# A change to a kernel

A Trainium2 kernel in raw Bass. Each change is traced through the code before it is run; then its result is given, and at the end why.

## The inputs

From the reference program:

~~~python
D_MODEL = 1024
BATCH = 1
SEQ = 512
DEPTH = 2
HEAD_DIM = 64
N_HEADS = D_MODEL // HEAD_DIM
N_KV_HEADS = 4
GRID_W = 64
NA_ROWS_MAX = 8
NA_COLS = 16
WINDOW = 128
BLOCK = 128
N_BUCKETS = 32
MAX_EXACT = 8
MAX_DISTANCE = 128
D_FF = 4 * D_MODEL
N_MIXERS = 2
N_A_LAYERS = (DEPTH + 1) // 2
N_B_LAYERS = DEPTH // 2
EPS = 1e-6
kernel_name = "hybrid_natten_swa_sqrelu_encoder"
_drawn_inputs = setup_inputs
def setup_inputs(seed: int = 0) -> dict:
    key = jax.random.key(seed)
    ks = jax.random.split(key, 14)
    f32 = jnp.float32
    D = D_MODEL
    kvd = N_KV_HEADS * HEAD_DIM
    res_scale = (2 * DEPTH) ** -0.5
    return {
        "x": jax.random.normal(ks[0], (BATCH, SEQ, D), f32),
        "mix_norm": 1.0 + 0.01 * jax.random.normal(ks[1], (DEPTH, D), f32),
        "mlp_norm": 1.0 + 0.01 * jax.random.normal(ks[2], (DEPTH, D), f32),
        "final_norm": 1.0 + 0.01 * jax.random.normal(ks[3], (D,), f32),
        "na_w_qkv": jax.random.normal(ks[4], (N_A_LAYERS, D, 3 * D), f32) * D ** -0.5,
        "na_rpb": 0.1 * jax.random.normal(ks[5], (N_A_LAYERS, N_HEADS, 2 * NA_ROWS_MAX - 1, 2 * NA_COLS - 1), f32),
        "na_w_o": jax.random.normal(ks[6], (N_A_LAYERS, D, D), f32) * D ** -0.5 * res_scale,
        "swa_w_qkv": jax.random.normal(ks[7], (N_B_LAYERS, D, D + 2 * kvd), f32) * D ** -0.5,
        "swa_sinks": 0.5 * jax.random.normal(ks[8], (N_B_LAYERS, N_HEADS), f32),
        "swa_w_o": jax.random.normal(ks[9], (N_B_LAYERS, D, D), f32) * D ** -0.5 * res_scale,
        "t5_rel_table": 0.1 * jax.random.normal(ks[10], (N_BUCKETS, N_HEADS), f32),
        "mlp_w_in": jax.random.normal(ks[11], (DEPTH, D, D_FF), f32) * D ** -0.5,
        "mlp_w_out": jax.random.normal(ks[12], (DEPTH, D_FF, D), f32) * D_FF ** -0.5 * res_scale,
    }
def setup_inputs(seed=0):
    import zlib
    import numpy as np
    out = dict(_drawn_inputs(seed))
    spreads = {}
    factors = {'mix_norm': 8.0,
     'mlp_norm': 6.749,
     'final_norm': 36.432,
     'na_rpb': 7.66,
     'swa_sinks': 8.0,
     't5_rel_table': 33.43}
    for name, (base, spread) in spreads.items():
        noise = np.random.default_rng([zlib.crc32(name.encode()), seed]).standard_normal(out[name].shape)
        drawn = base * np.exp(spread * noise) if base else spread * noise
        out[name] = __import__('jax').numpy.asarray(drawn.astype(out[name].dtype))
    for name, factor in factors.items():
        out[name] = (out[name] * factor).astype(out[name].dtype)
    return out
~~~

## The kernel

This version passes the check below. Parts that the changes do not touch are left out, as marked.

~~~python
import numpy as np
from contextlib import ExitStack
import concourse.bass as bass
from concourse import mybir
F32 = mybir.dt.float32
F32R = mybir.dt.float32r
ALU = mybir.AluOpType
ACT = mybir.ActivationFunctionType
P = 128
D, SEQ, FF = 1024, 512, 4096
HD, HEADS, KV = 64, 16, 4
TURN = 32
ROWS, COLS = 8, 64
NA_COLS = 16
KT = D // P
PAIRS = HEADS // 2
QT = SEQ // P
BLOCKS = 8
CHUNK = BLOCKS * P
# ... lines 20 to 27 left out
RPB_R, RPB_C = 2 * ROWS - 1, 2 * NA_COLS - 1
PITCH = 64
BIAS_RUN = (ROWS - 1) * PITCH + BIASC
SW_FIRST = [0, 4, 1, 2, 3, 5]
SW_BLOCKS = [(0, 2), (0, 3), (1, 3), (2, 2)]
# ... lines 33 to 37 left out
CH_SW, CH_SWO, CH_MLP1 = 96, 108, 116
CHUNKS = 180
GR_NA, GR_NAO, GR_MLP0, GR_SW, GR_SWO, GR_MLP1 = 0, 24, 32, 80, 92, 100
EARLY = 4
EARLY_BLOCKS = ([(g, k) for g in (0, 1) for k in range(4)]
                + [(g, k) for g in (0, 1) for k in (4, 5)] + [(0, 6), (1, 6), (2, 0), (3, 0)]
# ... lines 44 to 49 stand in the diff
TI_NA, TI_MLP0, TI_SW, TI_MLP1 = 0, 16, 48, 58
NORMS = 5
class At:
    def __init__(self, a, b=0, i=None):
        self.a, self.b, self.i = a, b, i
    def __add__(self, n):
        return At(self.a + n, self.b, self.i)
    def __mul__(self, n):
        return At(self.a * n, self.b * n, self.i)
    @property
    def v(self):
        return self.a if self.i is None or self.b == 0 else self.i * self.b + self.a
    @property
    def half(self):
        return At(self.a // 2, self.b // 2, self.i)
    @property
    def odd(self):
        return self.a % 2
def encoder(nc, xT, wstream, gains, rpb, sinks, rel_table, na_mask, onehot, out):
    t5_dram = nc.dram_tensor("t5_shifted", (QC, HEADS, T5_W), F32, kind="Internal").ap()
    rden_dram = nc.dram_tensor("inverse_sums", (2, TURN, P), F32, kind="Internal").ap()
    rpb_dram = nc.dram_tensor("rpb_reversed", (HEADS, RPB_R * PITCH), F32, kind="Internal").ap()
    with ExitStack() as ctx:
        def sb(name, shape, dt=F32):
            return ctx.enter_context(nc.sbuf_tensor(name, shape, dt))
        def sem(name):
            return ctx.enter_context(nc.semaphore(name))
        x = sb("x_res", [P, KT, SEQ])
        h_hi, h_lo = sb("h_hi", [P, KT, SEQ], F32R), sb("h_lo", [P, KT, SEQ], F32R)
        w_raw = sb("w_raw", [P, 2, CHUNK])
        w_hi, w_lo = sb("w_hi", [P, 2, CHUNK], F32R), sb("w_lo", [P, 2, CHUNK], F32R)
# ... lines 81 to 92 left out
        rpb_pad, rpb_in = sb("rpb_pad", [HEADS, RPB_R, PITCH]), sb("rpb_in", [HEADS, RPB_R, RPB_C])
# ... lines 94 to 96 left out
        scaled = sb("scaled", [P, 2, SEQ])
# ... lines 98 to 102 left out
        eps, one = sb("eps", [P, 1]), sb("one", [P, 1])
        sink, nsink = sb("sink", [P, HEADS]), sb("nsink", [P, HEADS])
        table = sb("table", [32, HEADS])
# ... lines 106 to 108 left out
        t5_row = vT[0:HEADS, :]
        last_std = sb("last_std", [P, 2, 2])
        sw_sink, sw_nsink = sb("sw_sink", [P, 2, 2]), sb("sw_nsink", [P, 2, 2])
        acc = [ctx.enter_context(nc.psum_tensor(f"acc{n}", [P, SEQ], F32)) for n in range(2)]
# ... lines 113 to 116 left out
        w_landed = [sem("w_landed0"), sem("w_landed1")]
        x_landed = [sem(f"x_landed{k}") for k in range(KT)]
        gain_landed, consts_landed, table_landed = sem("gain_landed"), sem("consts_landed"), sem("table_landed")
        rpb_landed, rpb_stored, t5_stored = sem("rpb_landed"), sem("rpb_stored"), sem("t5_stored")
        na_bias_landed = [sem("na_bias_landed0"), sem("na_bias_landed1")]
        t5_bias_landed = [sem("t5_bias_landed0"), sem("t5_bias_landed1")]
        y_stored, sinks_placed, rpb_reversed = sem("y_stored"), sem("sinks_placed"), sem("rpb_reversed")
        filled, pool_filled, ident_made = sem("filled"), sem("pool_filled"), sem("ident_made")
        t5_product, t5_cleared, t5_made = sem("t5_product"), sem("t5_cleared"), sem("t5_made")
        nsink_made = sem("nsink_made")
        w_hi_made, w_split, w_used = sem("w_hi_made"), sem("w_split"), sem("w_used")
        acc_taken = sem("acc_taken")
        early_done = sem("early_done")
        squared, tile_hi, tile_split = sem("squared"), sem("tile_hi"), sem("tile_split")
        x_prepared, h_split, sq_cleared = sem("x_prepared"), sem("h_split"), sem("sq_cleared")
        keys_doubled = sem("keys_doubled")
        idle_made, h_low, first_hi = sem("idle_made"), sem("h_low"), sem("first_hi")
        first_rstd_done, first_rstd_made = sem("first_rstd_done"), sem("first_rstd_made")
        stat_done, std_made, rstd_made = sem("stat_done"), sem("std_made"), sem("rstd_made")
        bias_made, logits_begun = sem("bias_made"), sem("logits_begun")
# ... lines 137 to 142 stand in the diff
        den_made, exp_made, na_first_logits = sem("den_made"), sem("exp_made"), sem("na_first_logits")
        o_shifted = sem("o_shifted")
        first_logits, first_queries_hi = sem("first_logits"), sem("first_queries_hi")
        o_hi_made, o_split = sem("o_hi_made"), sem("o_split")
        y_made = sem("y_made")
        last_rstd_done = sem("last_rstd_done")
# ... lines 149 to 154 left out
        def f32(ap):
            return ap.bitcast(F32)
# ... lines 157 to 168 left out
        def rpb_rows(heads, r):
            first = rpb_dram[heads, 1 + PITCH * r:]
            return bass.AP(first.tensor, first.offset, [[1, QC], [RPB_R * PITCH, 2], [1, BIAS_RUN]])
# ... lines 172 to 176 left out
        TOP, BOTTOM = slice(0, HD), slice(HD, P)
        na_probs = probs[:, 0:QT * ROWS * WC].rearrange("p (j n) -> p j n", j=QT)
        HEAD_ROWS = (TOP, BOTTOM)
        def q_stack(odd, hh):
            return (u_lo if hh else u_hi)[:, 8 + odd, :]
# ... lines 182 to 202 left out
        def sw_pt_part(t, n):
            first, blocks = SW_BLOCKS[n]
            first -= n // 2
            return sw_pt[:, t, first:first + blocks, :, n % 2, :].rearrange("p b h q -> p (b h) q")
        def sw_unit_by(p, n, by):
            return p + (n + by) // 4, (n + by) % 4
# ... lines 209 to 214 left out
        def _(sp):
            def load_weights(c, place=None):
                if c.a >= 2 or c.b:
                    sp.wait_ge(w_split, (c + -1).v)
                sp.dma_start(w_raw[:, c.odd, :], wstream[c.v if place is None else place]).then_inc(w_landed[c.odd], 16)
            def turn_inverse(p, g):
                sp.wait_ge(inv_turned, (p * 2 + (g + 1)).v)
                if p.a >= 1:
                    sp.wait_ge(o_summed, (p * 2 + (HEADS - 1 + g)).v)
# ... lines 224 to 265 left out
        def _(pool):
# ... lines 267 to 273 left out
            first = PITCH - NA_COLS - RPB_C
            nc.gpsimd.tensor_copy(rpb_pad[:, :, first:first + RPB_C], rpb_in[:, ::-1, ::-1]).then_inc(rpb_reversed, 1)
            pool.wait_ge(rpb_reversed, 1)
            pool.dma_start(rpb_dram, rpb_pad[:].rearrange("h r u -> h (r u)")).then_inc(rpb_stored, 16)
            def load_na_bias(pair):
                heads = bass.ds((pair * 2).v, 2)
                if pair.a >= 2 or pair.b:
                    pool.wait_ge(bias_made, (pair * 2 + -2).v)
                for r in range(ROWS):
                    pool.dma_start(bias[QC * r:QC * (r + 1), pair.odd, :, ROWS * PITCH - BIAS_RUN:],
                                   rpb_rows(heads, r)).then_inc(na_bias_landed[pair.odd], 16)
            def masked_bias(pair, g):
                if g == 0:
                    pool.wait_ge(na_bias_landed[pair.odd], ((pair.half + 1) * (16 * ROWS)).v)
                if pair.a >= 1 or pair.b:
                    pool.wait_ge(logits_made, (pair * 2 + (g - 1)).v)
                for i in range(4):
                    rows, j = bias_rows(pair.odd, i // 2), 2 * g + i % 2
# ... lines 292 to 295 left out
            def split_weights(c):
                pool.wait_ge(w_hi_made, c + 1)
                pool.wait_ge(w_split, c)
                nc.gpsimd.tensor_tensor(w_lo[:, c % 2, :], w_raw[:, c % 2, :], f32(w_hi[:, c % 2, :]),
                                        ALU.subtract).then_inc(w_split, 1)
            def load_t5_bias(pair):
                heads = bass.ds((pair * 2).v, 2)
                for a in range(P // QC):
# ... lines 304 to 309 stand in the diff
                nc.gpsimd.tensor_copy(sw_nsink[:, pair.odd, :], nsink[:, heads]).then_inc(sinks_placed, 1)
            pool.wait_ge(rpb_stored, 16)
            load_na_bias(At(0))
            pool.dma_start(sink[:], sinks.partition_broadcast(P)).then_inc(consts_landed, 16)
# ... lines 314 to 320 left out
            with pool.Fori(0, PAIRS // 2 - 1) as i:
                for n in range(1, 3):
                    pair = At(n, 2, i)
                    masked_bias(pair, 0)
                    load_na_bias(pair + 1)
                    masked_bias(pair, 1)
# ... lines 327 to 331 left out
            pool.wait_ge(bias_made, HEADS)
            pool.wait_ge(t5_stored, 16 * QC)
            pool.wait_ge(nsink_made, 1)
            for pair in range(2):
                load_t5_bias(At(pair))
                place_sinks(At(pair))
            split_weights(CH_MLP0 + 2)
            for kv in range(2):
                pool.wait_ge(tile_split, TI_SW + 2 * kv + 1)
                for hh in range(2):
# ... lines 342 to 347 stand in the diff
                    pool.wait_ge(probs_made, (pair * 4 + (UNITS_NA - 4)).v)
# ... lines 349 to 354 stand in the diff
            def product(dst, a, b, start, stop):
                nc.tensor.matmul(dst, a[0], b[0], start=start, stop=False)
                nc.tensor.matmul(dst, a[0], b[1], start=False, stop=False)
                return nc.tensor.matmul(dst, a[1], b[0], start=False, stop=stop)
            def h_tile(k):
                return h_hi[:, k, :], h_lo[:, k, :]
            def u_tile(k):
                return u_hi[:, k, :], u_lo[:, k, :]
            def part(c, g, tile, ks, k0=0, first=True, last=True, taken=False, bank=None, weights=None):
                hi, lo = weights or (w_hi[:, c.odd, :], w_lo[:, c.odd, :])
                bank = acc[g.odd][:] if bank is None else bank
                if ks[0] == 0:
                    pe.wait_ge(w_split, (c + 1).v)
                    if first and g.a >= 2 and not taken:
                        pe.wait_ge(acc_taken, (g + -1).v)
                for k in ks:
                    b = slice(k * P, (k + 1) * P)
                    ins = product(bank, (hi[:, b], lo[:, b]), tile(k0 + k),
                                  first and k == 0, last and k == BLOCKS - 1)
# ... lines 374 to 379 stand in the diff
                    (g, k), c, b = EARLY_BLOCKS[n], n // BLOCKS, slice(n % BLOCKS * P, (n % BLOCKS + 1) * P)
                    if n % BLOCKS == 0:
                        pe.wait_ge(w_split, ch + c + 1)
                    if k == 0 and g < 2:
                        pe.wait_ge(acc_taken, gr + g - 1)
                    if k == 0 and g == 2:
                        pe.wait_ge(logits_made, UNITS_NA + (4 * PAIRS if heads_before else 0))
                    if 2 * (k + 1) > heads:
                        heads = 2 * (k + 1)
                        pe.wait_ge(o_split, heads_before + heads)
                    bank = acc[g][:] if g < 2 else s_ps[:, g - 2, :]
                    odd = (ch + c) % 2
                    ins = product(bank, (w_hi[:, odd, b], w_lo[:, odd, b]), u_tile(k), k == 0, k == KT - 1)
                    if n % BLOCKS == BLOCKS - 1:
                        ins.then_inc(w_used, 1)
                    elif k == KT - 1:
                        ins.then_inc(early_done, 1)
# ... lines 397 to 408 left out
            def first_groups():
                for k in ALL:
                    pe.wait_ge(h_low, k + 1)
                    part(At(0), At(0), h_tile, [k])
                    if k == 1:
                        part(At(1), At(1), h_tile, [0])
                    if k == KT - 1:
                        first_statistics()
                    if k >= 1:
                        part(At(1), At(1), h_tile, [k])
# ... lines 419 to 422 left out
                part(At(2), At(2), h_tile, ALL, taken=True, bank=first_values, weights=(spare_hi, spare_lo))
# ... lines 424 to 475 left out
            def na_v_blocks(p, batch):
                if batch == 0:
                    pe.wait_ge(acc_taken, (p * 3 + (GR_NA + 3)).v)
# ... lines 479 to 484 left out
            def na_step(m, dense=True):
                p, c, g = m + -1, m * 3 + CH_NA, m * 3 + GR_NA
                def dense_part(n, first=0, last=KT):
                    if dense:
                        part(c + n, g + n, h_tile, ALL[first:last])
                    else:
                        start, stop = NA_EARLY[n]
                        early_part(CH_NAO, GR_NAO, 0, start + first, min(start + last, stop))
# ... lines 493 to 505 left out
            def output_projection(ch, gr, heads_before, start, with_table):
# ... lines 507 to 513 left out
                for n in range(2):
                    pe.wait_ge(acc_taken, gr + n + 1)
# ... lines 516 to 518 left out
            def last_group(split):
                pe.wait_ge(tile_split, split + HALF)
                for n, t in enumerate(half_tokens):
                    pe.wait_ge(acc_taken, LAST_G + n - 1)
                    bank = acc[1 - n][:, t]
                    for c in range(2):
                        if n == 0:
                            pe.wait_ge(w_split, CHUNKS - 1 + c)
# ... lines 527 to 540 left out
                    ins.then_inc(w_used, 1)
# ... lines 542 to 554 left out
            def mlp(ch, gr, ti, norm):
                for half in range(2):
                    c0, g0 = ch + 32 * half, gr + 24 * half
                    start = 0
                    if half == 0:
                        part_after_norm(At(c0), At(g0), norm)
                        part(At(c0 + 1), At(g0 + 1), h_tile, ALL)
                        start = 1
                    with pe.Fori(start, HALF // 2) as i:
                        for n in range(2):
                            part(At(c0 + n, 2, i), At(g0 + n, 2, i), h_tile, ALL)
                    split = ti + HALF * half
                    def down(n, i):
                        c, g = At(c0 + HALF + 2 * n, 4, i), At(g0 + HALF + n, 2, i)
                        pe.wait_ge(tile_split, split + BLOCKS)
                        part(c, g, u_tile, ALL, 0, True, False)
                        pe.wait_ge(tile_split, split + HALF - 2)
                        part(c + 1, g, u_tile, range(6), BLOCKS, False, True)
                        pe.wait_ge(tile_split, split + HALF)
                        part(c + 1, g, u_tile, range(6, BLOCKS), BLOCKS, False, True)
# ... lines 575 to 578 left out
                    if ends:
                        down(KT - 2, None)
                        last_group(split)
            def sw_scores(p, n):
                if n == 0:
# ... lines 584 to 589 stand in the diff
                    queries, keys = q_stack(p.odd, hh)[:, P * n:P * (n + 1)], slice(P * kb, P * (kb + nb))
                    nc.tensor.matmul(s_ps[:, hh, 0:nb * P], queries, k_stack_hi(p.odd, hh)[:, keys], start=True, stop=False)
                    ins = nc.tensor.matmul(s_ps[:, hh, 0:nb * P], queries, k_stack_lo(p.odd, hh)[:, keys], start=False,
                                           stop=True)
                ins.then_inc(scores_done, 1)
# ... lines 595 to 602 left out
            def sw_values(p, g):
                pe.wait_ge(pt_split, (sw_unit(p, 2 * g + 1) + 1).v)
                pe.wait_ge(o_summed, (p * 2 + (HEADS - 1 + g)).v)
# ... lines 606 to 617 left out
            def sw_v_blocks(kv):
                pe.wait_ge(acc_taken, GR_SW + 2 * kv + 3)
                if kv:
                    pe.wait_ge(v_split, UNITS_NA + 1)
                transpose_v([vT[:, b * P:(b + 1) * P] for b in range(QT)])
            def sw_step(m, before=True, last=None):
                p, c, g = m + -1, m + (CH_SW + 4), m + (GR_SW + 4)
                def dense_part(n):
# ... lines 626 to 647 stand in the diff
            pe.wait_ge(ident_made, 1)
            first_groups()
            na_step(At(1))
            with pe.Fori(0, 3) as i:
                for n in range(2):
                    na_step(At(2 + n, 2, i))
            na_step(At(8), dense=False)
            output_projection(CH_NAO, GR_NAO, 0, NA_EARLY[-1][1], True)
            mlp(CH_MLP0, GR_MLP0, TI_MLP0, 1)
            part_after_norm(At(CH_SW), At(GR_SW), 2)
            part(At(CH_SW + 1), At(GR_SW + 1), h_tile, ALL)
            part(At(CH_SW + 2), At(GR_SW + 2), h_tile, ALL)
            part(At(CH_SW + 3), At(GR_SW + 3), h_tile, range(4))
            sw_v_blocks(0)
# ... lines 662 to 670 stand in the diff
                for n in range(2):
                    sw_step(At(2 + n, 2, i))
            sw_step(At(6))
# ... lines 674 to 680 stand in the diff
        @block.scalar
        def _(act):
            def split_weights(c):
                if c.a >= 2:
                    act.wait_ge(w_used, (c + -1).v)
                act.wait_ge(w_landed[c.odd], ((c.half + 1) * 16).v)
                nc.scalar.copy(w_hi[:, c.odd, :], w_raw[:, c.odd, :]).then_inc(w_hi_made, 1)
            def prepare_x(n, k, landed):
# ... lines 689 to 693 left out
                if n < NORMS - 1:
                    nc.scalar.activation(h_hi[:, k.v, :], x[:, k.v, :], ACT.Copy, scale=gain_of(n, k))
# ... lines 696 to 720 left out
            def tile_high(g, e, dst, square=None, order=None):
                act.wait_ge(acc_taken, (g + 1).v)
                src = scaled[:, e.odd, :]
# ... lines 724 to 729 left out
            def queries_high(m):
                first = m.a == 0 and m.b == 0
                act.wait_ge(acc_taken, GR_SW + 2 if first else (m + (GR_SW + 5)).v)
                src = scaled[:, 1 if first else m.odd, :]
                nc.scalar.copy(q_stack(m.odd, 0)[TOP, :], src[TOP, :]).then_inc(first_queries_hi, 1)
                nc.scalar.copy(q_stack(m.odd, 1)[BOTTOM, :], src[BOTTOM, :]).then_inc(tile_hi, 1)
            def keys_high(kv):
                act.wait_ge(acc_taken, GR_SW + 3 * kv + 1)
# ... lines 738 to 803 left out
            def output_projection(ch, gr, norm):
                split_weights(At(ch + EARLY))
                for k in range(KT):
                    prepare_x(norm, At(k), lambda: act.wait_ge(acc_taken, gr + k + 1))
# ... lines 808 to 810 left out
            def last_squares():
                act.wait_ge(h_split, KT * NORMS - 2)
                for n, t in enumerate(half_tokens):
                    act.wait_ge(acc_taken, LAST_G + 1 + n)
# ... lines 815 to 822 left out
            def mlp(ch, gr, ti, sq, norm):
                for half in range(2):
# ... lines 825 to 838 left out
                    def down(n, i):
# ... lines 840 to 844 left out
                        if half == 1:
                            prepare_x(norm + 1, m, lambda: act.wait_ge(acc_taken, (g + 1).v))
# ... lines 847 to 857 left out
            def sw_exp(p, n, hh):
                g = n // 2
                if hh == 0:
                    act.wait_ge(first_logits, (p * 4 + (n + 1)).v)
                else:
                    act.wait_ge(logits_made, (sw_unit(p, n) + 1).v)
                ins = exponent(sw_probs(n, hh), g, 2 * hh + n % 2)
                if hh == 1:
                    ins.then_inc(probs_made, 1)
            def sw_sinks(p, g):
                if g == 0:
                    act.wait_ge(sinks_placed, (p + 1).v)
                for hh in range(2):
                    s = slice(2 * hh, 2 * hh + 2)
                    ins = nc.scalar.activation(esink[:, g, s], nmax[:, g, s], ACT.Exp, bias=sw_sink[:, p.odd, hh:hh + 1])
                ins.then_inc(esink_made, 1)
            def sw_pt_high(p, n):
                act.wait_ge(pt_done, (sw_unit(p, n) + 1).v)
                nc.scalar.copy(sw_pt_part(0, n), pt_ps[:, 0:2 * SW_BLOCKS[n][1], :]).then_inc(pt_hi_made, 1)
            def sw_o_high(p, g):
                act.wait_ge(o_summed, (p * 2 + (HEADS + g + 1)).v)
# ... lines 879 to 900 stand in the diff
            split_weights(At(0))
            act.wait_ge(gain_landed, 16)
            for k in range(KT):
                act.wait_ge(x_landed[k], 16)
                nc.scalar.activation(h_hi[:, k, :], x[:, k, :], ACT.Copy, scale=gain[:, k:k + 1]).then_inc(first_hi, 1)
# ... lines 906 to 911 left out
            na_step(At(1), before=False)
# ... lines 913 to 915 left out
            na_step(At(8), dense=False)
# ... lines 917 to 921 left out
            split_weights(At(CH_SW + 2))
            keys_high(0)
            split_weights(At(CH_SW + 3))
            queries_high(At(0))
            split_weights(At(CH_SW + 4))
            v_high(At(UNITS_NA), sw_v_hi[:, 0:4, :, :])
            split_weights(At(CH_SW + 5))
            keys_high(1)
            split_weights(At(CH_SW + 6))
            v_high(At(UNITS_NA + 1), sw_v_hi[:, 4:8, :, :])
            sw_step(At(1), before=False)
            with act.Fori(0, 3) as i:
                for n in range(2):
# ... lines 935 to 942 stand in the diff
        @block.vector
        def _(dve):
            def split_weights(c):
                dve.wait_ge(w_hi_made, (c + 1).v)
                nc.vector.tensor_tensor(w_lo[:, c.odd, :], w_raw[:, c.odd, :], f32(w_hi[:, c.odd, :]),
                                        ALU.subtract).then_inc(w_split, 1)
            def clear_squares(n):
                nc.vector.memset(sqsum[:], 0.0).then_inc(sq_cleared, 1)
            def finish_x(n, k):
                tile = k + KT * n
                dve.wait_ge(x_prepared, (tile + 1).v)
                if n < NORMS - 1:
                    nc.vector.scalar_tensor_tensor(out=h_lo[:, k.v, :], in0=x[:, k.v, :],
                                                   scalar=gain[:, bass.ds(tile.v, 1)], in1=f32(h_hi[:, k.v, :]),
                                                   op0=ALU.mult, op1=ALU.subtract).then_inc(h_low, 1)
# ... lines 958 to 966 left out
            def scale(c, g, dst, factor, op=ALU.mult, order=lambda t: t, bank=None):
                bank = acc[g.odd][:] if bank is None else bank
                dve.wait_ge(w_used, (c + 1).v)
                nc.vector.scalar_tensor_tensor(out=dst, in0=order(bank), scalar=factor,
                                               in1=order(rstd[:]), op0=op, op1=ALU.mult).then_inc(acc_taken, 1)
            def scale_tile(c, g, e, factor, op=ALU.mult):
                if e.a >= 2:
                    dve.wait_ge(tile_split, (e + -1).v)
                scale(c, g, scaled[:, e.odd, :], factor, op)
            def tile_low(e, dst, hi, order=(lambda t: t, lambda t: t)):
                dve.wait_ge(tile_hi, (e + 1).v)
                nc.vector.tensor_tensor(order[0](dst), order[1](scaled[:, e.odd, :]), order[0](f32(hi)),
                                        ALU.subtract).then_inc(tile_split, 1)
            def v_low(batch, hi, lo):
                dve.wait_ge(v_hi_made, (batch + 1).v)
                nc.vector.tensor_tensor(lo, misc_ps[:].rearrange("p n (h d) -> p n h d", h=2), f32(hi),
                                        ALU.subtract).then_inc(v_split, 1)
            def pt_low(unit, blocks):
                dve.wait_ge(pt_hi_made, (unit + 1).v)
                nc.vector.tensor_tensor(pt_lo[:, 0:blocks, :], pt_ps[:, 0:blocks, :], f32(pt_hi[:, 0:blocks, :]),
                                        ALU.subtract).then_inc(pt_split, 1)
# ... lines 988 to 1004 left out
            def na_o_low(p, g):
                unit = p * 2 + g
                dve.wait_ge(o_hi_made, (unit + 1).v)
                nc.vector.tensor_tensor(half_tiles(u_lo[:, p.v, :], g), o_t.rearrange("p j (r c) -> p j r c", c=QC),
                                        half_tiles(f32(u_hi[:, p.v, :]), g), ALU.subtract).then_inc(o_split, 1)
# ... lines 1010 to 1025 left out
            def first_low(k):
                dve.wait_ge(first_hi, k + 1)
                nc.vector.scalar_tensor_tensor(out=h_lo[:, k, :], in0=x[:, k, :], scalar=gain[:, k:k + 1],
                                               in1=f32(h_hi[:, k, :]), op0=ALU.mult, op1=ALU.subtract).then_inc(h_low, 1)
# ... lines 1030 to 1036 left out
            def first_tiles():
                dve.wait_ge(w_hi_made, 3)
                nc.vector.tensor_tensor(spare_lo, w_raw[:, 0, :], f32(spare_hi), ALU.subtract).then_inc(w_split, 1)
# ... lines 1040 to 1081 left out
            def add_to_x(c, g, k):
                dve.wait_ge(w_used, (c + 1).v)
                nc.vector.tensor_tensor(x[:, k.v, :], acc[g.odd][:], x[:, k.v, :], ALU.add).then_inc(acc_taken, 1)
            def add_early(ch, done_before, k):
                if k < EARLY - 1:
                    dve.wait_ge(early_done, done_before + k + 1)
                else:
                    dve.wait_ge(w_used, ch + EARLY)
                bank = acc[k][:] if k < 2 else s_ps[:, k - 2, :]
                nc.vector.tensor_tensor(x[:, k, :], bank, x[:, k, :], ALU.add).then_inc(acc_taken, 1)
# ... lines 1092 to 1107 left out
            def last_norm():
                def add(n):
                    t = half_tokens[n]
                    dve.wait_ge(w_used, CHUNKS - 1 + n)
                    nc.vector.tensor_tensor(x[:, KT - 1, t], acc[1 - n][:, t], x[:, KT - 1, t],
                                            ALU.add).then_inc(acc_taken, 1)
# ... lines 1114 to 1132 left out
            def mlp(ch, gr, ti, norm):
                for half in range(2):
# ... lines 1135 to 1143 left out
                    if half == 0:
                        hidden(At(0), split=False)
                        dve.wait_ge(w_split, c0 + 3)
# ... lines 1147 to 1172 left out
            def sw_logits(p, n):
                unit = sw_unit(p, n)
                dve.wait_ge(scores_done, (unit + 1).v)
                if n == 0:
                    dve.wait_ge(t5_bias_landed[p.odd], ((p.half + 1) * (16 * P // QC)).v)
                    dve.wait_ge(sinks_placed, (p + 1).v)
                dve.wait_ge(pt_done, (unit + -1).v)
                dve.sem_inc(logits_begun, 1)
                kb, nb = SW_BLOCKS[n]
                at = (kb - n + 1) * P
                for hh in range(2):
                    ins = logits(sw_probs(n, hh), s_ps[:, hh, 0:nb * P], bias[:, p.odd, hh, at:at + nb * P], sw_nsink[:, p.odd, hh:hh + 1],
                                 n // 2, 2 * hh + n % 2)
                    if hh == 0:
                        ins.then_inc(first_logits, 1)
                ins.then_inc(logits_made, 1)
            def sw_inverse(p, g):
                made = p * 4 + (HEADS + 2 * g)
                dve.wait_ge(esink_made, (p * 2 + (g + 1)).v)
                nc.vector.tensor_tensor(dens_of(rden, g), rsum[:, g, :], esink[:, g, :], ALU.add).then_inc(den_made, 1)
                dve.wait_ge(den_made, (made + 1).v)
                if p.b or p.a or g:
                    dve.wait_ge(inv_turned, (p * 2 + g).v)
                else:
                    dve.wait_ge(inv_cleared, 1)
                nc.vector.reciprocal(sw_inv[:, g, 0:QT], dens_of(rden, g)).then_inc(den_made, 1)
                dve.wait_ge(den_made, (made + 2).v)
                nc.vector.transpose(sw_turned[:, g, :], sw_inv[:, g, :]).then_inc(inv_turned, 1)
            def sw_pt_low(p, n):
                dve.wait_ge(pt_hi_made, (sw_unit(p, n) + 1).v)
                nc.vector.tensor_tensor(sw_pt_part(1, n), pt_ps[:, 0:2 * SW_BLOCKS[n][1], :], f32(sw_pt_part(0, n)),
                                        ALU.subtract).then_inc(pt_split, 1)
            def sw_normalise(p, g):
                dve.wait_ge(pv_done, (sw_unit(p, 2 * g + 1) + 1).v)
                dve.wait_ge(rden_landed[g], ((p + 1) * 32).v)
                if p.a or p.b:
                    dve.wait_ge(o_split, (p * 2 + (HEADS - 1 + g)).v)
                bank = flat(sw_bank(g)).rearrange("p (h n) -> p h n", h=2)
                for hh in range(2):
                    rows = HEAD_ROWS[hh]
                    ins = nc.vector.tensor_tensor(sw_o[g][rows, :], bank[rows, hh, :], sw_rden[rows, g, :], ALU.mult)
                ins.then_inc(o_summed, 1)
            def sw_o_low(p, g):
                dve.wait_ge(o_hi_made, (p * 2 + (HEADS + g + 1)).v)
                nc.vector.tensor_tensor(half_blocks(u_lo[:, p.v, :], g), sw_o[g], half_blocks(f32(u_hi[:, p.v, :]), g),
                                        ALU.subtract).then_inc(o_split, 1)
            def scale_first_queries():
                scale_tile(At(CH_SW + 1), At(GR_SW + 1), At(TI_SW + 1), HD ** -0.5)
            def scale_queries(m):
                scale_tile(m + (CH_SW + 4), m + (GR_SW + 4), m + (TI_SW + 2), HD ** -0.5)
# ... lines 1223 to 1229 stand in the diff
                        dve.wait_ge(tile_hi, TI_SW + 2 if first else (m + (TI_SW + 3)).v)
                    own, other = HEAD_ROWS[hh], HEAD_ROWS[1 - hh]
                    ins = nc.vector.tensor_tensor(q_stack(m.odd, hh)[other, :], src[own, :],
                                                  f32(q_stack(m.odd, hh)[own, :]), ALU.subtract)
                ins.then_inc(tile_split, 1)
            def keys_low(kv):
                dve.wait_ge(tile_hi, TI_SW + 2 * kv + 1)
                for hh in range(2):
                    own = HEAD_ROWS[hh]
                    ins = nc.vector.tensor_tensor(k_stack_lo(kv, hh)[own, :], scaled[own, 0, :],
                                                  f32(k_stack_hi(kv, hh)[own, :]), ALU.subtract)
# ... lines 1241 to 1271 stand in the diff
            dve.wait_ge(filled, 1)
            nc.vector.tensor_copy(idle_a[:], ones[:]).then_inc(idle_made, 1)
            nc.vector.tensor_copy(idle_b[:].rearrange("p (a b) -> p a b", a=QT),
                                  ones[:, None, :].to_broadcast([P, QT, P])).then_inc(idle_made, 1)
# ... lines 1276 to 1289 left out
            na_step(At(1), before=False)
# ... lines 1291 to 1293 left out
            na_step(At(8), dense=False)
# ... lines 1295 to 1301 left out
            nc.vector.tensor_copy(t5_row[:, P - 1:P - 1 + RELS], flat(misc_ps[:])[0:HEADS, 0:RELS]).then_inc(t5_made, 1)
# ... lines 1303 to 1306 left out
            scale_tile(At(CH_SW), At(GR_SW), At(TI_SW), 1.0)
            split_weights(At(CH_SW + 2))
            keys_low(0)
            scale_first_queries()
            split_weights(At(CH_SW + 3))
            queries_low(At(0))
            dve.wait_ge(t5_stored, 16 * QC)
            scale(At(CH_SW + 2), At(GR_SW + 2), vT[:, :], 1.0)
            split_weights(At(CH_SW + 4))
            v_low(At(UNITS_NA), sw_v_hi[:, 0:4, :, :], sw_v_lo[:, 0:4, :, :])
            scale_tile(At(CH_SW + 3), At(GR_SW + 3), At(TI_SW + 2), 1.0)
            split_weights(At(CH_SW + 5))
            keys_low(1)
            dve.wait_ge(vt_done, UNITS_NA + 1)
            scale(At(CH_SW + 4), At(GR_SW + 4), vT[:, :], 1.0)
            sw_logits(At(0), 0)
            v_low(At(UNITS_NA + 1), sw_v_hi[:, 4:8, :, :], sw_v_lo[:, 4:8, :, :])
            sw_step(At(1), before=False)
            with dve.Fori(0, 3) as i:
# ... lines 1326 to 1335 stand in the diff
            sw_o_low(At(7), 1)
            output_projection(CH_SWO, GR_SWO, 3)
            mlp(CH_MLP1, GR_MLP1, TI_MLP1, 3)
def blocks_of(w):
    k, m = w.shape
    t = w.reshape(k // P, P, m // P, P).transpose(2, 0, 1, 3).reshape(-1, BLOCKS, P, P)
    return t.transpose(0, 2, 1, 3).reshape(-1, P, CHUNK)
def projection_blocks(w):
    t = w.reshape(KT, P, KT, P).transpose(2, 0, 1, 3)
    early = np.stack([t[g, k] for g, k in EARLY_BLOCKS]).reshape(EARLY, BLOCKS, P, P)
# ... lines 1346 to 1368 left out
def kernel(x, mix_norm, mlp_norm, final_norm, na_w_qkv, na_rpb, na_w_o, swa_w_qkv, swa_sinks, swa_w_o,
# ... lines 1370 to 1376 left out
    sw_q = sw[:, :D].reshape(D, HEADS, HD)[:, heads].reshape(D, D)
# ... lines 1378 to 1409 left out
~~~

## The check

Each version is built for the chip and then run in the instruction-level simulator with its race detector on. The run must end, and the outputs must be finite and agree with the reference within bounds. A version can fail by a data race, a semaphore race, a deadlock, NaN or inf, wrong values, a read of memory that it has not written, or a refusal by the build. The simulator fills memory that was never written with NaN and refuses most reads of bytes that still belong to an earlier tile.

## Change 1, to the kernel above

~~~diff
--- before.py
+++ after.py
@@ -44,6 +44,7 @@
                 + [(g, k) for k in range(1, 5) for g in (2, 3)]
                 + [(g, k) for k in (5, 6) for g in (2, 3)] + [(g, 7) for g in range(EARLY)])
 LAST_OUT = 24
+SW_PRODUCTS = (14, 17, 19, 22, 24, 0, 3, 7, 10, 14)
 NA_EARLY = [(0, 8), (8, 14), (14, 20)]
 SPLIT_AFTER = {0: 5, 2: 6, 4: 7, 6: 8, 7: 9}
 UNITS_NA = 2 * PAIRS
@@ -137,6 +138,7 @@
         scores_done, logits_made, probs_made = sem("scores_done"), sem("logits_made"), sem("probs_made")
         pt_done, pt_hi_made, pt_split, pv_done = sem("pt_done"), sem("pt_hi_made"), sem("pt_split"), sem("pv_done")
         o_added, o_summed, esink_made = sem("o_added"), sem("o_summed"), sem("esink_made")
+        first_queries_lo = sem("first_queries_lo")
         inv_cleared, inv_turned = sem("inv_cleared"), sem("inv_turned")
         rden_stored, rden_landed = ([sem(f"{n}{g}") for g in range(2)] for n in ("rden_stored", "rden_landed"))
         vt_done, v_hi_made, v_split = sem("vt_done"), sem("v_hi_made"), sem("v_split")
@@ -304,6 +306,13 @@
                     at = P - QC - QC * a
                     pool.dma_start(bias[QC * a:QC * (a + 1), pair.odd, :, 0:BAND], t5_dram[:, heads, at:at + BAND]
                                    ).then_inc(t5_bias_landed[pair.odd], 16)
+            def queries_low(m):
+                own, other = HEAD_ROWS
+                pool.wait_ge(first_queries_hi, (m + 1).v)
+                pool.wait_ge(sinks_placed, (m + 1).v)
+                nc.gpsimd.tensor_tensor(q_stack(m.odd, 0)[other, :], scaled[own, m.odd, :], f32(q_stack(m.odd, 0)[own, :]),
+                                        ALU.subtract).then_inc(first_queries_lo, 1)
+                pool.wait_ge(first_queries_lo, m.v)
             def place_sinks(pair):
                 heads = bass.ds((pair * 2).v, 2)
                 nc.gpsimd.tensor_copy(sw_sink[:, pair.odd, :], sink[:, heads])
@@ -342,6 +351,7 @@
                     nc.gpsimd.tensor_copy(k_stack_lo(kv, hh)[HEAD_ROWS[1 - hh], :],
                                           f32(k_stack_lo(kv, hh)[HEAD_ROWS[hh], :])).then_inc(keys_doubled, 1)
                     pool.wait_ge(keys_doubled, 2 * kv + hh + 1)
+            queries_low(At(1))
             with pool.Fori(1, PAIRS // 2) as i:
                 for n in range(2):
                     pair = At(n, 2, i)
@@ -349,6 +359,7 @@
                     pool.wait_ge(esink_made, (pair * 2 + -2).v)
                     load_t5_bias(pair)
                     place_sinks(pair)
+                    queries_low(pair)
             split_weights(CH_MLP1 + 2)
         @block.tensor
         def _(pe):
@@ -374,6 +385,16 @@
                 if ks[-1] == BLOCKS - 1:
                     ins.then_inc(w_used, 1)
             ALL = range(BLOCKS)
+            def part_products(c, g, start, stop):
+                if start == 0:
+                    pe.wait_ge(w_split, (c + 1).v)
+                    pe.wait_ge(acc_taken, (g + -1).v)
+                for i in range(start, stop):
+                    k, (w, h) = i // 3, ((w_hi, h_hi), (w_hi, h_lo), (w_lo, h_hi))[i % 3]
+                    ins = nc.tensor.matmul(acc[g.odd][:], w[:, c.odd, k * P:(k + 1) * P], h[:, k, :], start=i == 0,
+                                           stop=i == 3 * BLOCKS - 1)
+                if stop == 3 * BLOCKS:
+                    ins.then_inc(w_used, 1)
             def early_part(ch, gr, heads_before, start, stop):
                 heads = 0
                 for n in range(start, stop):
@@ -584,6 +605,8 @@
                     first = p.a == 0 and p.b == 0
                     pe.wait_ge(tile_split, TI_SW + 2 if first else (p + (TI_SW + 3)).v)
                     pe.wait_ge(keys_doubled, 2 if first else 4)
+                    if not first:
+                        pe.wait_ge(first_queries_lo, p.v)
                 pe.wait_ge(logits_made, sw_unit(p, n).v)
                 kb, nb = SW_BLOCKS[n]
                 for hh in range(2):
@@ -626,22 +649,26 @@
                     if last == 8:
                         early_part(CH_SWO, GR_SWO, HEADS, n + 4, n + 5)
                     elif n < 4:
-                        part(c, g, h_tile, [4 + n])
+                        part_products(c, g, SW_PRODUCTS[n], SW_PRODUCTS[n + 1])
                     elif last == 7:
                         early_part(CH_SWO, GR_SWO, HEADS, n - 4, n - 3)
                     else:
-                        part(c + 1, g + 1, h_tile, [n - 4])
+                        part_products(c + 1, g + 1, SW_PRODUCTS[n + 1], SW_PRODUCTS[n + 2])
                 for n in range(4):
                     if before or n >= 1:
                         sw_transpose(*sw_unit_by(p, n, -1))
+                    if n == 1:
+                        sw_scores(p, 2)
                     dense_part(2 * n)
-                    if n < 3 or last != 8:
+                    if n != 1 and (n < 3 or last != 8):
                         sw_scores(*sw_unit_by(p, n, 1))
                     dense_part(2 * n + 1)
                     if n == 0 and before:
                         sw_values(p + -1, 1)
                     if n == 2:
                         sw_values(p, 0)
+                    if n == 3 and last == 8:
+                        dense_part(2 * n + 2)
             pe.wait_ge(idle_made, 2)
             keep_busy(12)
             pe.wait_ge(filled, 1)
@@ -662,9 +689,9 @@
             part(At(CH_SW + 3), At(GR_SW + 3), h_tile, range(4, 8))
             part(At(CH_SW + 4), At(GR_SW + 4), h_tile, ALL)
             sw_scores(At(0), 0)
-            part(At(CH_SW + 5), At(GR_SW + 5), h_tile, range(2))
+            part_products(At(CH_SW + 5), At(GR_SW + 5), 0, 6)
             sw_v_blocks(1)
-            part(At(CH_SW + 5), At(GR_SW + 5), h_tile, range(2, 4))
+            part_products(At(CH_SW + 5), At(GR_SW + 5), 6, SW_PRODUCTS[0])
             pe.wait_ge(v_split, UNITS_NA + 2)
             sw_step(At(1), before=False)
             with pe.Fori(0, 2) as i:
@@ -674,7 +701,7 @@
             sw_step(At(7), last=7)
             sw_step(At(8), last=8)
             sw_transpose(At(7), 3)
-            early_part(CH_SWO, GR_SWO, HEADS, 12, 16)
+            early_part(CH_SWO, GR_SWO, HEADS, 13, 16)
             sw_values(At(7), 1)
             output_projection(CH_SWO, GR_SWO, HEADS, 2 * BLOCKS, False)
             mlp(CH_MLP1, GR_MLP1, TI_MLP1, 3)
@@ -879,22 +906,27 @@
                 nc.scalar.copy(half_blocks(u_hi[:, p.v, :], g), sw_o[g]).then_inc(o_hi_made, 1)
             def sw_step(m, before=True, dense=True):
                 p = m + -1
-                for n in range(4):
-                    if before or n >= 1:
-                        sw_pt_high(*sw_unit_by(p, n, -1))
-                    if n == 0 and before:
-                        sw_o_high(p + -1, 0)
-                    if n == 2 and dense:
-                        queries_high(m)
-                    sw_exp(p, n, 0)
-                    sw_exp(p, n, 1)
-                    if n == 1:
-                        sw_sinks(p, 0)
-                    if n == 2 and before:
-                        sw_o_high(p + -1, 1)
-                    if n == 3:
-                        split_weights(m + (CH_SW + 6))
-                        sw_sinks(p, 1)
+                if before:
+                    sw_pt_high(p + -1, 3)
+                for n in range(2):
+                    for hh in range(2):
+                        sw_exp(p, n, hh)
+                sw_sinks(p, 0)
+                sw_pt_high(p, 0)
+                if before:
+                    sw_o_high(p + -1, 0)
+                sw_pt_high(p, 1)
+                for hh in range(2):
+                    sw_exp(p, 2, hh)
+                if dense:
+                    queries_high(m)
+                if before:
+                    sw_o_high(p + -1, 1)
+                sw_exp(p, 3, 0)
+                sw_pt_high(p, 2)
+                sw_exp(p, 3, 1)
+                split_weights(m + (CH_SW + 6))
+                sw_sinks(p, 1)
             act.dma_start(gain[:], gains).then_inc(gain_landed, 16)
             act.wait_ge(filled, 2)
             load_sqrt()
@@ -935,8 +967,8 @@
                     sw_step(At(2 + n, 2, i))
             sw_step(At(8), dense=False)
             sw_pt_high(At(7), 3)
+            split_weights(At(CH_SWO + 3))
             sw_o_high(At(7), 0)
-            split_weights(At(CH_SWO + 3))
             sw_o_high(At(7), 1)
             output_projection(CH_SWO, GR_SWO, 3)
             mlp(CH_MLP1, GR_MLP1, TI_MLP1, 32, 3)
@@ -1223,7 +1255,7 @@
             def queries_low(m):
                 first = m.a == 0 and m.b == 0
                 src = scaled[:, 1 if first else m.odd, :]
-                for hh in range(2):
+                for hh in range(0 if first else 1, 2):
                     if hh == 0:
                         dve.wait_ge(first_queries_hi, (m + 1).v)
                     else:
@@ -1241,31 +1273,33 @@
                 ins.then_inc(tile_split, 1)
             def sw_step(m, before=True, dense=True):
                 p = m + -1
-                for n in range(4):
-                    if n == 0 and before:
-                        sw_normalise(p + -1, 0)
-                    if before or n >= 1:
-                        sw_pt_low(*sw_unit_by(p, n, -1))
-                    if n == 0 and before:
-                        sw_inverse(p + -1, 1)
-                    if n < 3 or dense:
-                        sw_logits(*sw_unit_by(p, n, 1))
-                    if n == 0:
-                        split_weights(m + (CH_SW + 5))
-                    if n == 0 and before:
-                        sw_o_low(p + -1, 0)
-                    if n == 1 and dense:
-                        scale_queries(m)
-                    if n == 1:
-                        sw_inverse(p, 0)
-                    if n == 2 and before:
-                        sw_normalise(p + -1, 1)
-                    if n == 2 and dense:
-                        queries_low(m)
-                    if n == 2 and before:
-                        sw_o_low(p + -1, 1)
-                    if n == 3 and not dense:
-                        split_weights(m + (CH_SW + 6))
+                if before:
+                    sw_inverse(p + -1, 1)
+                    sw_pt_low(p + -1, 3)
+                sw_logits(p, 1)
+                split_weights(m + (CH_SW + 5))
+                if before:
+                    sw_normalise(p + -1, 0)
+                sw_pt_low(p, 0)
+                sw_logits(p, 2)
+                if dense:
+                    scale_queries(m)
+                sw_pt_low(p, 1)
+                if before:
+                    sw_o_low(p + -1, 0)
+                sw_logits(p, 3)
+                if before:
+                    sw_normalise(p + -1, 1)
+                if dense:
+                    queries_low(m)
+                sw_inverse(p, 0)
+                sw_pt_low(p, 2)
+                if dense:
+                    sw_logits(p + 1, 0)
+                if before:
+                    sw_o_low(p + -1, 1)
+                if not dense:
+                    split_weights(m + (CH_SW + 6))
             nc.vector.memset(sw_inv[:], 1.0).then_inc(inv_cleared, 1)
             nc.vector.memset(ones[:], 1.0).then_inc(filled, 1)
             nc.vector.memset(eps[:], EPS).then_inc(filled, 1)
@@ -1326,10 +1360,10 @@
                 for n in range(2):
                     sw_step(At(2 + n, 2, i))
             sw_step(At(8), dense=False)
+            sw_inverse(At(7), 1)
             sw_pt_low(At(7), 3)
-            sw_inverse(At(7), 1)
+            split_weights(At(CH_SWO + 3))
             sw_normalise(At(7), 0)
-            split_weights(At(CH_SWO + 3))
             sw_o_low(At(7), 0)
             sw_normalise(At(7), 1)
             clear_squares(3)
~~~

### Trace

1. Hunks, in order.
- `SW_PRODUCTS`: cut points of a group's 24 matmuls.
- New semaphore `first_queries_lo`.
- New Pool `queries_low(m)`: reads `scaled[TOP, m.odd]` and `q_stack(m.odd,0)[TOP]`, writes `q_stack(m.odd,0)[BOTTOM]`; waits on `first_queries_hi`, `sinks_placed`, `first_queries_lo`.
- Pool calls it for `At(1)`, then for pairs 2 to 7 in the loop.
- PE `part_products`: `acc[g.odd]`, `w_split`, `acc_taken`, `w_used`.
- PE `sw_scores` waits `first_queries_lo >= p`.
- PE `sw_step`: new cuts, `sw_scores(p,2)` moved ahead of `dense_part(2)`, one extra `dense_part(8)` for `last == 8`.
- PE prologue uses `part_products` 0..6 and 6..14; the tail `early_part` starts at 13.
- ACT `sw_step` and tail reordered.
- DVE `queries_low` skips `hh == 0` unless first; DVE `sw_step` and tail reordered.

2. Product coverage. Is every product issued once? For n<4 the ranges on chunk c are 14-17, 17-19, 19-22, 22-24. For n=4..7, indices n+1 and n+2 give 0-3, 3-7, 7-10, 10-14 on c+1. Step m=1 has c = CH_SW+5, which the prologue filled 0..14. Step 7 finishes CH_SW+11 = 107, and CH_SWO = 108 follows. `start=i == 0` opens the group and `w_used` rises once at stop 24. Early blocks: step 7 issues 0..3, step 8 issues 4..11 plus `dense_part(8)` = 12, and the tail issues 13..15. The coverage is complete.

3. Legality of the Pool instruction. All three operands are SBUF. Both inputs start at partition 0 and the output at partition 64. The Pool copy into `k_stack_lo(kv, hh)[HEAD_ROWS[1 - hh], :]` shifts partitions likewise, and the Pool `split_weights` writes F32R with a subtract. The Trainium skill does not say whether the build refuses the two combined, so this stays a small open risk.

4. Who now guards Pool's read of `scaled`? ACT's `queries_high(m)` waits `acc_taken >= m+GR_SW+5`, which is DVE's `scale_queries(m)`, then raises `first_queries_hi` to m+1. Pool waits for m+1, so its read follows the write. The next write of the slot is `scale_queries(m+2)`, with e = m+2+TI_SW+2. It waits `tile_split >= e-1` = m+TI_SW+3, DVE's own `queries_low(m)`, which no longer covers head 0. Another chain is needed: `scale_queries(m+2)` runs in DVE step m+2, after `sw_logits(m,0)` of step m. That call waits `scores_done` for unit (m,0), which PE raises after `pe.wait_ge(first_queries_lo, p.v)` with p=m. Pool's count is 1 after m=1 and m after m. The chain holds.

5. Pool's write of `q_stack(m.odd,0)[BOTTOM]` against PE's reads for pair m-2. DVE's `scale_queries(m)` in step m follows `sw_logits(m-2,3)` of step m-1, which waited on the last scores of pair m-2. ACT then Pool follow through `acc_taken` and `first_queries_hi`. ACT's later rewrite of TOP for m+2 follows `scale_queries(m+2)`, hence step 4's chain. Both orders close.

6. `first_queries_lo` itself. Pool increments, then waits `>= m`, so increment m is complete before the next is issued. `sinks_placed >= m+1` is met by Pool's own `place_sinks(m)`, issued earlier; two exist before m=1.

7. Does Pool's new blocking close a cycle? Pool order: q(1), then for pair 2 wait `probs_made >= UNITS_NA+4` (unit (0,3)) and `esink_made >= 2`, load, place, q(2).
- q(1) needs ACT `queries_high(1)` in step 1, after `sw_exp(0,2)`. That needs DVE `sw_logits(0,2)` and `scale_queries(1)`, which waits `w_used` for CH_SW+5. PE raises it in `dense_part(3)`, after `sw_transpose(0,0)` and `sw_scores(0,2)`. None of these needs q(1).
- PE's `sw_scores(1,0)` at n=3 waits for q(1). ACT's `sw_exp(0,3)` and `sw_sinks(0,1)` come after `queries_high(1)` and do not need pair 1.
- q(2) needs ACT step 2, after `sw_sinks(0,1)` of step 1, which is what Pool waited on first. `sw_sinks(1,0)` needs `sinks_placed >= 2`, already there.
- q(7) feeds PE step 7; step 8 has no queries. The Pool side has no cycle.

8. PE/ACT/DVE cycle in a middle step. `sw_transpose`, `exponent`, `logits` and the rest of `turn_inverse` are left out; their waits are not guessed.
- DVE: `sw_pt_low(p,0)` needs ACT `sw_pt_high(p,0)`, which needs PE `sw_transpose(p,0)` at n=1. Before it PE runs `sw_values(p-1,1)`, waiting `pt_split` for (p-1,3) and `o_summed >= 2p+HEADS-2`, that is normalise(p-2,1) from the previous step. Both precede.
- DVE `split_weights(m+CH_SW+5)` needs ACT's split at the end of step m-1, which waits `w_used` for CH_SW+m+3, raised mid step m-1.
- `sw_logits(p,2)` waits `pt_done >= unit-1`, transpose (p,0), and scores (p,2), issued right after it. Scores need `logits_made` for (p,1), earlier on DVE.
- `sw_logits(p,3)` needs transpose (p,1) and scores (p,3) at n=2. DVE's `sw_pt_low(p,0)` and ACT's exp (p,1) precede.
- `sw_values(p,0)` needs `sw_pt_low(p,1)` and normalise(p-1,0), both early on DVE.
- normalise(p-1,1) waits `o_split >= 2p+HEADS-2`, o_low(p-2,1), done. `turn_inverse(p-1,1)` needs `o_summed >= 2p+HEADS-2`, done.
- normalise(p-1,0) needs inverse (p-1,0) from the previous step.
No cycle appears.

9. Counter order. `o_summed`, `o_split`, `o_hi_made`, `pt_hi_made`, `pt_split`, `den_made`, `inv_turned` and `esink_made` still rise in (p,g) or (p,n) order. Inverses run (p-1,1), (p,0); o_low runs (p-1,0), (p-1,1). `tile_split` rises once per `queries_low`, on the `hh == 1` instruction.

10. `nmax`, `rsum`, `esink` after the reorder.
- `nmax[:, g=0]` is rewritten by `sw_logits(p+1,0)`, which now follows `sw_inverse(p,0)` and its `esink_made` wait, so ACT's reads are finished.
- `nmax[:, g=1]` is rewritten by `sw_logits(p,2)`, after `sw_inverse(p-1,1)` at the head of the step.
- ACT's exp (p+1,0) rewrites `rsum[:,0]` after `first_logits` from `sw_logits(p+1,0)`, which comes after the `den_made` wait in `sw_inverse(p,0)`. The same holds for g=1 via `sw_logits(p,2)`.
- `sw_sinks(p+1,0)` follows those exps, so `esink` is free.
- `sw_sinks(p,0)` reads `nmax` after `sw_exp(p,1,1)` waited `logits_made`.

11. `sw_pt` and `sw_o`. `sw_pt_high(p,0)` overwrites what `sw_values(p-1,0)` read. It waits `pt_done` of transpose (p,0), later on PE, and matmuls complete in program order per the Trainium skill's "TensorE: Matmul & The Clock Gate". `sw_pt_high(p,2)` stands after `sw_values(p-1,1)` the same way. Normalise(p,g) rewrites `sw_o[g]`: for g=0 it waits `o_split >= 2p+HEADS-1`, o_low(p-1,0); for g=1, 2p+HEADS, o_low(p-1,1). Step 8 quoted one less; the corrected target for normalise(p-1,1) is 2p+HEADS-2, since 2(p-1)+HEADS-1+1 gives that value, so step 8 stands. It is o_low(p-2,1).

12. Tail. Early blocks 4..12 have k up to 5 and need `o_split >= HEADS+12`, o_low(5,1) at the end of DVE step 7. Block 8 needs the split of CH_SWO+1, early in DVE step 8. Block 12 is (0,6) and needs HEADS+14, o_low(6,1), at the end of DVE step 8. That needs `sw_pt_low(7,2)` from transpose (7,2), issued before it, and ACT `sw_o_high(6,1)`. The end-of-step split of CH_SWO+2 comes after and needs `w_used` from block 7. ACT's split of CH_SWO+3 waits `w_used >= CH_SWO+2`, block 15, which PE issues after transpose (7,3); blocks 14 and 15 need `logits_made` only. DVE's normalise(7,0) follows that split and `sw_values(7,1)` does not wait for it. The tail ends.

13. Weighing. No fault was followed to a failure. The riskiest new access is Pool's read of `scaled[own, m.odd, :]`, closed by `pe.wait_ge(first_queries_lo, p.v)` through `scores_done`. Residual risk lies in the unprinted waits and step 3. The forecast is a pass.

Verdict before the run: it passes the check (chance of passing: 70 in 100).

### Result

The version passed the check. It also gave the right result on a Trainium2 chip.

## Why change 1 passed

A near version failed with a data race:

~~~text
RaceCondition: Serialization hazard (Pool instruction with Q7 core 0 writing SBUF partitions 64-79 then Pool instruction with Q7 core 4 writing SBUF partitions 64-79): the earlier instruction is Pool instruction #184 and engine Pool is only synchronized with Pool instructions through #183 when the current instruction issues; two Q7 cores both reading, or both writing, the same 16 SBUF partitions at the same time can corrupt data and hang the Pool engine (seen on trn2 hardware). Make the Pool engine wait for the earlier instruction's completion before it issues the current one.
Earlier instruction:
[cut]
~~~

From that version to this one:

~~~diff
--- before.py
+++ after.py
@@ -310,6 +310,8 @@
                 own, other = HEAD_ROWS
                 pool.wait_ge(first_queries_hi, (m + 1).v)
+                pool.wait_ge(sinks_placed, (m + 1).v)
                 nc.gpsimd.tensor_tensor(q_stack(m.odd, 0)[other, :], scaled[own, m.odd, :], f32(q_stack(m.odd, 0)[own, :]),
                                         ALU.subtract).then_inc(first_queries_lo, 1)
+                pool.wait_ge(first_queries_lo, m.v)
             def place_sinks(pair):
                 heads = bass.ds((pair * 2).v, 2)
~~~

Pool's new `queries_low` reads TOP and writes `q_stack(m.odd, 0)[other, :]`, partitions 64-127. Its Pool neighbours, the `place_sinks` copies, cover all 128 partitions.

The deciding rule comes from the message: two Q7 cores must not both write, or both read, the same 16 partitions at once, so Pool must wait for the earlier instruction's completion.

The message names no pair. Likely #184 is `queries_low(At(1))`, core 0 writing 64-79, and the later one is the `sw_sink` copy for pair 2, on core 4. The waits between them, `probs_made` at UNITS_NA+4 and `esink_made` at 2, depend on pair 0 and not on that subtract. `pool.wait_ge(first_queries_lo, m.v)` closes the gap. `pool.wait_ge(sinks_placed, (m + 1).v)` closes the reverse order; removing either wait alone was not run. In the passing kernel the shifted key copies were held by `pool.wait_ge(keys_doubled, 2 * kv + hh + 1)`.

The Trainium skill's "GPSIMD Engine Reference" agrees that consecutive Pool instructions are no barrier, but describes stale reads. The message goes further: the operands here are different tensors. The near version on a chip was not run.

The trace in hindsight. The trace missed the main risk. Step 6 counted both Pool waits correctly, but only as semaphore bookkeeping; step 13 named the `scaled` read instead. Steps 4, 5 and 7 carried the forecast.

Step 11 mispairs readers: "`sw_pt_high(p,0)` overwrites what `sw_values(p-1,0)` read". Units 0 and 2 share `n % 2` and start block 0, so the last reader is `sw_values(p-1,1)`, and for unit (p,2) `sw_values(p,0)`; PE issues both before the matching transposes. Its "one less" is false: 2p+HEADS-2 is two below 2p+HEADS, correct for pair p-1.

Step 12: "4..12 have k up to 5"; block 12 has k=6.

Steps 8, 10 and 11 rested on left-out lines. The build accepted step 3's instruction.

To carry over. When a Pool instruction whose output starts on other partitions than its inputs is added, check that a wait on a completion semaphore or an explicit drain stands between it and the Pool instructions on both sides in which another Q7 core also writes, or also reads, the same 16 partitions, even in other tensors.
